# A change to a kernel

A Trainium2 kernel in raw Bass. Each change is traced through the code before it is run; then its result is given, and at the end why.

## The inputs

From the reference program:

~~~python
D_MODEL = 1024
BATCH = 1
SEQ = 256
DEPTH = 1
DEC_BATCH = 8
DEC_SEQ = 4
PAST_LEN = 2048
PAGE_SIZE = 128
D_RNN = D_MODEL
N_GATE_BLOCKS = 8
GATE_BLOCK = D_RNN // N_GATE_BLOCKS
CONV_A_WIDTH = 4
RG_C = 8.0
D_CONF = D_MODEL
CONF_WIDTH = 31
N_EXPERTS = 32
TOP_K = 4
D_EXPERT = D_MODEL
SWIGLU_LIMIT = 7.0
SWIGLU_ALPHA = 1.702
EPS = 1e-6
D_IN = D_RNN + 2 * D_CONF + 2 * D_MODEL
kernel_name = 'hawk_conformer_moe_parallel_step'
_drawn_inputs = setup_inputs
def setup_inputs(seed: int = 0) -> dict:
    key = jax.random.key(seed)
    ks = jax.random.split(key, 40)
    f32 = jnp.float32
    nrm = lambda k, shape, s: jax.random.normal(k, shape, f32) * s
    L = DEPTH
    lam_u = jax.random.uniform(ks[10], (L, D_RNN), f32, minval=0.9, maxval=0.999)
    lam_s = lam_u ** (1.0 / RG_C)
    return {
        'x_prompt': nrm(ks[0], (BATCH, SEQ, D_MODEL), 1.0),
        'x_sample': nrm(ks[1], (DEC_BATCH, DEC_SEQ, D_MODEL), 1.0),
        'state_conv_a': nrm(ks[2], (L, DEC_BATCH, CONV_A_WIDTH - 1, D_RNN), 1.0),
        'state_h': nrm(ks[3], (L, DEC_BATCH, D_RNN), 0.5),
        'state_conf': nrm(ks[4], (L, DEC_BATCH, CONF_WIDTH - 1, D_CONF), 0.5),
        'g_mix': 1.0 + nrm(ks[5], (L, D_MODEL), 0.02),
        'w_in': nrm(ks[6], (L, D_MODEL, D_IN), D_MODEL ** -0.5),
        'w_conv_a': nrm(ks[7], (L, CONV_A_WIDTH, D_RNN), CONV_A_WIDTH ** -0.5),
        'b_conv_a': nrm(ks[8], (L, D_RNN), 0.02),
        'w_rg_a': nrm(ks[9], (L, N_GATE_BLOCKS, GATE_BLOCK, GATE_BLOCK), GATE_BLOCK ** -0.5),
        'b_rg_a': nrm(ks[11], (L, D_RNN), 0.02),
        'w_rg_x': nrm(ks[12], (L, N_GATE_BLOCKS, GATE_BLOCK, GATE_BLOCK), GATE_BLOCK ** -0.5),
        'b_rg_x': nrm(ks[13], (L, D_RNN), 0.02),
        'rg_lambda': jnp.log(lam_s) - jnp.log1p(-lam_s),
        'w_conf_dw': nrm(ks[14], (L, CONF_WIDTH, D_CONF), CONF_WIDTH ** -0.5),
        'b_conf_dw': nrm(ks[15], (L, D_CONF), 0.02),
        'g_conf_ln': 1.0 + nrm(ks[16], (L, D_CONF), 0.02),
        'b_conf_ln': nrm(ks[17], (L, D_CONF), 0.02),
        'w_conf_pw': nrm(ks[18], (L, D_CONF, D_MODEL), D_CONF ** -0.5),
        'b_conf_pw': nrm(ks[19], (L, D_MODEL), 0.02),
        'w_out': nrm(ks[20], (L, D_MODEL, D_MODEL), D_MODEL ** -0.5),
        'g_ffn': 1.0 + nrm(ks[21], (L, D_MODEL), 0.02),
        'w_router': nrm(ks[22], (L, D_MODEL, N_EXPERTS), D_MODEL ** -0.5),
        'b_router': nrm(ks[23], (L, N_EXPERTS), 0.01),
        'w_gate': nrm(ks[24], (L, N_EXPERTS, D_MODEL, D_EXPERT), D_MODEL ** -0.5),
        'b_gate': nrm(ks[25], (L, N_EXPERTS, D_EXPERT), 0.02),
        'w_up': nrm(ks[26], (L, N_EXPERTS, D_MODEL, D_EXPERT), D_MODEL ** -0.5),
        'b_up': nrm(ks[27], (L, N_EXPERTS, D_EXPERT), 0.02),
        'w_down': nrm(ks[28], (L, N_EXPERTS, D_EXPERT, D_MODEL), D_EXPERT ** -0.5),
        'b_down': nrm(ks[29], (L, N_EXPERTS, D_MODEL), 0.02),
        'g_final': 1.0 + nrm(ks[30], (D_MODEL,), 0.02),
    }
def setup_inputs(seed=0):
    import zlib
    import numpy as np
    out = dict(_drawn_inputs(seed))
    spreads = {}
    factors = {'b_rg_a': 12.833,
     'b_conf_ln': 3.131,
     'b_router': 3.109,
     'b_gate': 6.605,
     'b_up': 8.0,
     'b_down': 6.285,
     'g_final': 21.28,
     'b_rg_x': 5.056}
    for name, (base, spread) in spreads.items():
        noise = np.random.default_rng([zlib.crc32(name.encode()), seed]).standard_normal(out[name].shape)
        drawn = base * np.exp(spread * noise) if base else spread * noise
        out[name] = __import__('jax').numpy.asarray(drawn.astype(out[name].dtype))
    for name, factor in factors.items():
        out[name] = (out[name] * factor).astype(out[name].dtype)
    return out
~~~

## The kernel

This version passes the check below. Parts that the changes do not touch are left out, as marked.

~~~python
from contextlib import ExitStack
import numpy as np
import concourse.bass as bass
from concourse import mybir
from concourse.alu_op_type import AluOpType as ALU
ACT = mybir.ActivationFunctionType
F32 = mybir.dt.float32
BF16 = mybir.dt.bfloat16
I32 = mybir.dt.int32
AX_X = mybir.AxisListType.X
P = 128
D = 1024
NT = D // P
T_P = 256
SEQS, STEPS = 8, 4
T_S = SEQS * STEPS
T = T_P + T_S
TILES = 3
T_PAD = TILES * P
KA, KC = 4, 31
HA, HC = KA - 1, KC - 1
E = 32
CAP = 64
EPS = 1e-6
RG_C = 8.0
LIMIT, ALPHA = 7.0, 1.702
W_DW, W_CA, B_CA, B_RA, B_RX, LAM, B_DW, G_LN, B_LN, B_PW = 0, 31, 35, 36, 37, 38, 39, 40, 41, 42
N_PAR = 43
SLOTS = 6
KQ = NT // 2
# ... lines 31 to 36 stand in the diff
OUT_BANKS = (BK_OUT, BK_GU, BK_SEL)
def mixer_jobs():
    jobs = [(f"hn{k}", "v") for k in range(NT)]
    for c in range(NT):
        jobs += [(f"va{c}", "a"), (f"vb{c}", "a")]
        if c == 0:
            jobs += [("par", "v")]
        if c == 1:
            jobs += [("sta", "a")] + [(f"stc{i}", "a") for i in range(4)]
    jobs += [(f"xa{c}", "a") for c in range(NT)]
    jobs += [(f"ga{c}", "a") for c in range(4)]
    jobs += [(f"ga{c}", "a") for c in range(4, NT)]
    jobs += [("gb0", "a"), ("gb1", "a"), ("mean", "v")]
    jobs += [(f"gb{c}", "a") for c in (2, 3, 4)]
    jobs += [("var", "v")]
    for c in range(NT):
        if c == 3:
            jobs += [("gb5", "a")] + [(f"st{h}", "a") for h in range(2)]
        jobs += [(f"r{c}", "a"), (f"i{c}", "a")]
    jobs += [("gb6", "a"), ("gb7", "a")]
    jobs += [(f"pw{c}", "v") for c in range(NT)]
    jobs += [(f"ho{h}", "a") for h in range(2)]
    jobs += [(n, "v") for n in ("out2", "out00", "ht2a", "ht2b", "out01", "logits2", "ht0a", "ht0b", "out10", "logits0",
                                "ht1a", "out11", "ht1b", "logits1", "rank")]
    return jobs
JOBS = mixer_jobs()
JOB = {name: j for j, (name, _) in enumerate(JOBS)}
def emptied_before(j, who):
    return sum(w == who for _, w in JOBS[:j + 1])
def build(nc, A, O):
    with ExitStack() as ctx:
        def sb(name, shape, dt=F32):
            return ctx.enter_context(nc.sbuf_tensor(name, shape, dt))
        def sem(name):
            return ctx.enter_context(nc.semaphore(name))
# ... lines 72 to 81 left out
        slot_no = sb("slot_no", [P, CAP])
        bias_rows = sb("bias_rows", [P, E], BF16)
# ... lines 84 to 96 left out
        rank = sb("rank", [P, TILES, E])
        rnk2 = sb("rnk2", [P, TILES, E])
        counts = sb("counts", [P, E + 1], I32)
        cntf = sb("cntf", [P, E + 1])
        WS = 21504
        ws = sb("ws", [P, WS])
# ... lines 103 to 155 left out
        x_e = take(2 * NT * CAP).rearrange("p (k b s) -> p k b s", b=2, k=NT)
        hid_t_w = take(2 * NT * CAP)
# ... lines 158 to 167 left out
        sel = take(2 * TILES * CAP // 2).bitcast(BF16).rearrange("p (i b s) -> p i b s", b=2, i=TILES)
        sel_w_w = take(TILES * 2 * CAP)
# ... lines 170 to 173 left out
        pick = take(2 * 2 * CAP // 2).bitcast(BF16).rearrange("p (b m s) -> p b m s", b=2, m=2)
        early_down = [w_rg_w[:, 0:D], w_rg_w[:, D:2 * D], ws[:, SLOT + D:SLOT + 2 * D], st_rows[:, :]]
        early_down += [spare[:, k * D:(k + 1) * D] for k in range(4)]
        ps = ctx.enter_context(nc.psum_tensor("ps", [P, 8, 512], F32))
# ... lines 178 to 180 left out
        inv_ps = ps[:, BANKS, 0:T]
# ... lines 182 to 186 left out
        s_gain = sem("g_mix_loaded")
# ... lines 188 to 200 left out
        empt_v = sem("psum_emptied_by_vector")
# ... lines 202 to 220 left out
        s_vsum = sem("tiles_summed")
        s_vsq = sem("squares_summed_over_tiles")
        s_lam = sem("decay_exponent_ready")
        s_lexp = sem("decay_exponential_ready")
        s_sp = sem("decay_scales_ready")
        s_aw = sem("decay_and_tanh_ready")
        s_w = sem("tanh_used")
        s_rtt = sem("root_of_tanh_ready")
        s_hs = sem("states_ready")
        s_ln = sem("layer_norm_ready")
        s_sil = sem("silu_gate_ready")
        s_s = sem("silu_ready")
        s_m = sem("merged_ready")
        s_rep = sem("sample_rows_repeated")
        s_hn = sem("h_factor_ready")
        s_split = sem("h_parts_cast")
        s_rest = sem("h_rest_ready")
        s_low = sem("h_low_parts_ready")
        s_selp = sem("first_pair_selections_ready")
        s_raw = sem("raw_parts_cast")
        s_rawr = sem("raw_rests_ready")
# ... lines 242 to 248 stand in the diff
        s_cnt = sem("counts_ready")
        s_sel = sem("selections_ready")
        s_selw = sem("weighted_selections_ready")
        s_pick = sem("gate_up_bias_picks_ready")
        s_pickd = sem("down_bias_picks_ready")
        s_xg = sem("piece_inputs_gathered")
        s_xe = sem("piece_inputs_in_sbuf")
        s_gc = sem("gate_clamped")
        s_uc = sem("up_clamped")
        s_gu0 = sem("first_gate_up_complete")
        s_dearly = sem("early_down_complete")
        s_last = sem("last_rows_landed")
        s_sig = sem("gate_sigmoid_ready")
        s_prod = sem("gate_up_product_ready")
        s_hid = sem("hidden_ready")
        s_htp = sem("hidden_turned")
        s_hts = sem("hidden_t_in_sbuf")
        s_stp = sem("selection_turned")
        s_sts = sem("selection_t_in_sbuf")
        s_y = sem("piece_output_in_sbuf")
        s_sc = sem("output_spread_to_tokens")
# ... lines 270 to 288 left out
        def cols(t):
            return slice(t // KQ * 512 + t % KQ, (t // KQ + 1) * 512, KQ)
# ... lines 291 to 296 left out
        def later(e, n):
            return 2 if type(e) is not int or e > n else 0
        def gu_chunk(e, q):
            return 6 * e - 3 + q - later(e, EARLY + 1)
        def d_chunk(e, q):
            return 6 * e + 7 + q - later(e, EARLY) - (4 if type(e) is int and e == E - 1 else 0)
# ... lines 303 to 307 left out
        def landed_by(m0, e=0):
# ... lines 309 to 311 left out
            apart = 16 if type(m0) is int and m0 >= N_CHUNKS and slot_of(m0) in (slot_of(N_CHUNKS - 2), slot_of(N_CHUNKS - 1)) else 0
# ... lines 313 to 315 left out
        EV = lambda name: emptied_before(JOB[name], "v")
# ... lines 317 to 319 left out
        def longest(eng):
            eng.wait_ge(s_cnt, 1)
            return eng.value_load(counts[0:1, E:E + 1], min_val=0, max_val=T)
        def more_pieces(eng, most, piece, before=None, after=None):
            with eng.If(most > CAP):
                done = eng.alloc_register("pieces_done")
                eng.reg_mov(done, 0)
                with eng.Fori(1, -(-T // CAP)) as r:
                    if before is not None:
                        before(r)
                    with eng.Fori(0, E) as e:
                        count = eng.value_load(counts[0:1, bass.ds(e, 1)], min_val=0, max_val=T)
                        with eng.If(count > r * CAP):
                            piece(e, eng.snap(done), r)
                            eng.reg_add(done, done, 1)
                if after is not None:
                    after()
        with nc.Block() as block:
            @block.sync
            def _(sp):
                for i in range(2):
                    sp.dma_start(acc[:, i, :], A["x_prompt"][0, i * P:(i + 1) * P, :]).then_inc(s_x[i], 16)
                for n in range(MIX_CHUNKS):
# ... lines 343 to 347 left out
                    if n == 4:
# ... lines 349 to 351 left out
                                     A["w_router"][0].rearrange("(q p k) e -> p q k e", q=2, k=KQ)).then_inc(s_rt, 16)
                        sp.dma_start(b_rt[:], A["b_router"].to_broadcast([P, E])).then_inc(s_rt, 16)
                        sp.dma_start(g_ffn[:].rearrange("p (q k) -> p q k", q=2),
                                     A["g_ffn"][0].rearrange("(q p k) -> p q k", q=2, k=KQ)).then_inc(s_rt, 16)
                    if n >= SLOTS:
                        sp.wait_ge(filled, JOB[LAST_FILL[n - SLOTS]] + 1)
                    for h in range(2):
                        if n < 10:
                            c = w_in_cols(n, h)
                            dst = slot_half(n, h).rearrange("p (k n) -> p k n", k=NT)
                            sp.dma_start(dst, w_in[:, :, c:c + 256]).then_inc(s_va if n + h == 0 else landed[n % SLOTS], 16)
                        elif n < 12:
                            k = 4 * (n - 10) + 2 * h
                            dst = slot_half(n, h).rearrange("p (k n) -> p k n", k=2)
                            sp.dma_start(dst, w_pw[:, k:k + 2, :]).then_inc(landed[n % SLOTS], 16)
                        else:
                            dst = slot_half(n, h).rearrange("p (k n) -> p k n", k=4)
                            cols = slice((n - 12) * 512, (n - 11) * 512)
                            sp.dma_start(dst, w_out[:, 4 * h:4 * h + 4, cols]).then_inc(landed[n % SLOTS], 16)
                def load(e, m, slot, kind, q):
                    if type(m) is int and m < SLOTS:
# ... lines 373 to 378 stand in the diff
                    m = q - 1 if e == 0 else gu_chunk(e, q)
                    load(e, m, slot_of(m), "gu", q)
                load_gu(0, 1)
                def load_early(k):
                    sp.dma_start(early_down[k], w_down[EARLY, k // KQ, :, k % KQ * D:(k % KQ + 1) * D]).then_inc(s_early, 16)
                sp.wait_ge(empt_a, EA("st1"))
                sp.dma_start(flat(O[4][0]), st_rows[0:HC, :]).then_inc(s_st, 16)
                for s in range(SEQS):
                    sp.dma_start(O[7][0][s, HC - STEPS:, :], st_rows[R_VS + s * STEPS:R_VS + (s + 1) * STEPS, :]).then_inc(s_st, 16)
                sp.dma_start(flat(O[2][0]), st_rows[R_XP:R_XS, :]).then_inc(s_st, 16)
                sp.dma_start(flat(O[5][0]), st_rows[R_XS:N_NEW, :]).then_inc(s_st, 16)
                sp.wait_ge(filled, JOB["i7"] + 1)
                for k in range(2):
                    load_early(k)
                sp.wait_ge(s_st, N_ST)
                load_early(3)
                load_gu(0, 2)
                sp.wait_ge(filled, JOB["gb7"] + 1)
                sp.wait_ge(s_hs, 1)
                for h in range(2):
                    sp.dma_start(spare[:, h * HALF:(h + 1) * HALF],
# ... lines 400 to 420 left out
                with sp.Fori(EARLY + 2, E) as e:
                    for q in range(4):
                        load(e, gu_chunk(e, q), slot_of(gu_chunk(EARLY + 2, q)), "gu", q)
# ... lines 424 to 433 left out
                def load_piece(e, n, r):
                    for q in range(6):
                        load(e, N_CHUNKS + 6 * n + q, slot_of(N_CHUNKS + q), "gu" if q < 4 else "d", q % 4)
# ... lines 437 to 443 left out
            def _(pool):
# ... lines 445 to 454 left out
                pool.iota(slot_no[:], [[1, CAP]], base=1, channel_multiplier=0,
                          allow_small_or_imprecise_dtypes=True).then_inc(s_const, 1)
                pool.wait_ge(s_const, 5)
                pool.tensor_tensor(cntf[:, 0:E], ident[:, 0:E], ident[:, E:2 * E], ALU.add).then_inc(s_seed, 1)
                pool.wait_ge(s_seed, 3)
                pool.tensor_tensor(bias_rows[:], cntf[:, 0:E], ident[:, 2 * E:3 * E], ALU.add).then_inc(s_const, 1)
# ... lines 461 to 464 left out
                pool.wait_ge(empt_v, EV("hn7"))
# ... lines 466 to 484 left out
                for c in range(0, NT, 2):
# ... lines 486 to 492 left out
                    if c == 0:
                        pool.wait_ge(empt_v, EV("par"))
# ... lines 495 to 498 left out
                    for cc in (c, c + 1):
                        pool.wait_ge(s_v, 2 * cc + 2)
                        v = vx[:, cc, HC + T_P:].rearrange("p (s t) -> p s t", s=SEQS)
                        w = par[:, cc, W_DW:W_DW + KC].unsqueeze(1).to_broadcast([P, SEQS, KC])
# ... lines 503 to 537 left out
                pool.dma_start(g_fin, A["g_final"].rearrange("(a d) -> a d", a=1).to_broadcast([P, D])).then_inc(s_gfin, 16)
                pool.wait_ge(s_store, N_STORES)
            @block.scalar
            def _(act):
                act.dma_start(acc[0:T_S, 2, :], flat(A["x_sample"])).then_inc(s_x[2], 16)
                act.dma_start(g_mix[:], A["g_mix"][0].rearrange("(p k) -> p k", k=NT)).then_inc(s_gain, 16)
# ... lines 544 to 563 left out
                act.copy(inv_all, inv_ps).then_inc(s_inv_sb, 1)
# ... lines 565 to 600 left out
                act.wait_ge(empt_v, EV("mean"))
# ... lines 602 to 604 left out
                act.wait_ge(empt_v, EV("var"))
# ... lines 606 to 654 left out
                for n, i in enumerate((2, 0)):
                    if i == 2:
                        act.wait_ge(s_rep, 1)
                    else:
                        act.wait_ge(empt_v, EV("out01"))
# ... lines 660 to 663 left out
                def half(c):
                    return slice(c * 512, (c + 1) * 512)
# ... lines 666 to 672 left out
                act.wait_ge(empt_v, EV("out10"))
# ... lines 674 to 676 left out
                act.wait_ge(empt_v, EV("out11"))
# ... lines 678 to 699 left out
                def sigmoid(k):
                    act.wait_ge(s_gc, k + 1)
                    if not (type(k) is int and k == 0):
                        act.wait_ge(s_hid, k)
                    act.activation(sig_e, g_e, ACT.Sigmoid, scale=ALPHA).then_inc(s_sig, 1)
                def selection(g):
                    act.wait_ge(s_stp, g + 1)
                    act.copy(sel_t, ps[:, BK_SEL, 0:T_PAD]).then_inc(s_sts, 1)
                def output(k, d, last_chunk, bk=BK_D):
                    if type(k) is int and k == EARLY:
# ... lines 710 to 712 left out
                    for h in range(2):
                        ins = act.copy(y_e[d * CAP:(d + 1) * CAP, h * 512:(h + 1) * 512], ps[h * CAP:(h + 1) * CAP, bk, :])
# ... lines 715 to 720 left out
                def expert(e, b, pair):
# ... lines 722 to 725 left out
                    if type(e) is not int or e < E - 1:
# ... lines 727 to 738 left out
                def last_output(c, halves, done):
                    act.wait_ge(used, d_chunk(E - 1, c) + 1)
                    for h in halves:
                        ins = act.copy(y_e[CAP:2 * CAP, c * 512 + h * 256:c * 512 + (h + 1) * 256],
                                       ps[h * CAP:(h + 1) * CAP, (BK_X, BK_D)[c], 0:256])
# ... lines 744 to 781 left out
            def _(pe):
                def fill(name):
                    j = JOB[name]
                    if j >= BANKS:
                        if emptied_before(j - BANKS, "a"):
                            pe.wait_ge(empt_a, emptied_before(j - BANKS, "a"))
                        if emptied_before(j - BANKS, "v"):
                            pe.wait_ge(empt_v, emptied_before(j - BANKS, "v"))
# ... lines 790 to 804 left out
                for i in range(TILES):
                    n = min(P, T - i * P)
                    ins = nc.tensor.matmul(inv_ps[:, i * P:i * P + n], ones[0:n, :], inv_diag[0:n, i, 0:n], start=True, stop=True)
# ... lines 808 to 812 left out
                def w_in_job(name, n, h, i):
                    w = slot_half(n, h).rearrange("p (k n) -> p k n", k=NT)
                    z = fill(name)
                    for k in range(NT):
                        if name == "va0":
                            pe.wait_ge(empt_v, EV(f"hn{k}"))
# ... lines 819 to 922 left out
                def logits_half(i, h, z):
                    pe.wait_ge(empt_v, EV(f"ht{i}{'ab'[h]}"))
# ... lines 925 to 951 left out
                for h in range(2):
                    turn_h(0, h, (empt_v, EV(f"out0{h}")))
# ... lines 954 to 957 left out
                for k in range(NT):
                    if k == NT // 2:
                        turn_h(1, 0, (empt_v, EV("out10")))
# ... lines 961 to 965 left out
                turn_h(1, 1, (empt_v, EV("out11")))
                keep_warm(fill("rank"), 2)
                logits_half(1, 1, z).then_inc(filled, 1)
                z = fill("rank")
# ... lines 970 to 978 left out
                def slot_factors(z):
# ... lines 980 to 982 left out
                    nc.tensor.matmul(z, ones_h[0:T_S, :], sel[0:T_S, 2].rearrange("p b s -> p (b s)"),
                                     start=False, stop=True).then_inc(s_fac, 1)
                def gather_half(bk, half):
                    for n in range(4):
                        t = 4 * half + n
                        z = ps[:, bk, n * 2 * CAP:(n + 1) * 2 * CAP]
                        for s in range(3):
                            for i in range(2):
                                nc.tensor.matmul(z, h_split[:, s, i, cols(t)], sel[:, i].rearrange("p b s -> p (b s)"),
                                                 start=(s == 0 and i == 0), stop=False)
                        ins = nc.tensor.matmul(z, h_rows[:, cols(t)], sel[:, 2].rearrange("p b s -> p (b s)"),
                                               start=False, stop=True)
                    ins.then_inc(s_xg, 1)
                def gather(k, b):
                    pe.wait_ge(s_sel, k - 1)
                    pe.wait_ge(s_xe, k)
                    for t in range(NT):
                        z = ps[:, BK_X, t * CAP:(t + 1) * CAP]
# ... lines 1001 to 1006 left out
                def gather_pair(e, half):
                    if half == 0:
                        pe.wait_ge(s_sel, e)
                        if type(e) is int and e == 2:
# ... lines 1011 to 1014 left out
                    gather_half(BK_X, half)
                def gate_up_bias(k, b, m, bk=BK_GU):
                    if m == 0:
                        pe.wait_ge(s_pick, k + 1)
                    if not (type(k) is int and k < 2):
                        pe.wait_ge((s_gc, s_uc)[m], k)
                    for h in range(2):
                        nc.tensor.matmul(ps[h * CAP:(h + 1) * CAP, bk + m, :], pick[:, b, 0, :],
                                         bias[:, m, h * 512:(h + 1) * 512], start=True, stop=False)
                def gate_up_rows(b, q, w, last=False, bk=BK_GU):
                    w = w.rearrange("p (k n) -> p k n", k=KQ)
                    for t in range(KQ):
                        for h in range(2):
                            ins = nc.tensor.matmul(ps[h * CAP:(h + 1) * CAP, bk + q // 2, :], x_e[:, KQ * (q % 2) + t, b, :],
                                                   w[:, t, h * 512:(h + 1) * 512], start=False, stop=(last and t == KQ - 1))
                    return ins
                def gate_up_chunk(b, q, slot, fill, bk=BK_GU, last=None):
                    pe.wait_ge(landed[slot], fill)
                    gate_up_rows(b, q, ring[:, slot, :], q % 2 == 1 if last is None else last, bk).then_inc(used, 1)
                def gate_up(k, b, slots, fills, spread=None, early_waits=None, paired=True):
                    gate_up_bias(k, b, 0)
                    pe.wait_ge(s_xe, k + (2 - b if paired else 1))
                    for q in range(4):
                        if q == 2:
                            gate_up_bias(k, b, 1)
                        gate_up_chunk(b, q, slots[q], fills[q])
                        if spread is not None and q < TILES:
# ... lines 1042 to 1044 left out
                def turn_selection(k, g):
                    pe.wait_ge(s_selw, k + 1)
                    if not (type(g) is int and g == 0):
                        pe.wait_ge(s_sts, g)
                    for i in range(TILES):
                        ins = turn(ps[:, BK_SEL, i * P:(i + 1) * P], sel_w[:, i].rearrange("p d s -> p (d s)"))
                    ins.then_inc(s_stp, 1)
                def hidden_ready(k):
                    pe.wait_ge(s_hid, k + 1)
                    if not (type(k) is int and k == 0):
# ... lines 1055 to 1059 left out
                def down_bias(k, b, bk=BK_D):
                    pe.wait_ge(s_hts, k + 1)
                    pe.wait_ge(s_pickd, k + 1)
                    if not (type(k) is int and k == 0):
# ... lines 1064 to 1067 left out
                    for h in range(2):
                        nc.tensor.matmul(ps[h * CAP:(h + 1) * CAP, bk, :], pick[:, b, 1, :],
                                         bias[:, 2, h * 512:(h + 1) * 512], start=True, stop=False)
                def down_rows(b, k0, rows, bk=BK_D):
                    for k, w in enumerate(rows, k0):
                        for h in range(2):
                            ins = nc.tensor.matmul(ps[h * CAP:(h + 1) * CAP, bk, :], hid_t[:, b, k % KQ, k // KQ, :],
# ... lines 1075 to 1079 left out
                def down(k, b, slots, fills, gathered=None):
                    for q in range(2):
                        if gathered is not None:
# ... lines 1083 to 1085 left out
                        down_chunk(b, q, slots[q], fills[q])
                def spread_tile(k, g, i, rows=P, bk=None):
# ... lines 1088 to 1090 left out
                    if bk is None:
                        bk = BK_OUT
                        if not (type(g) is int and g == 0 and i == 0):
# ... lines 1094 to 1096 left out
                            ins = nc.tensor.matmul(ps[:, bk + h, :], sel_t[0:rows, i * P:(i + 1) * P],
                                                   y_e[0:rows, h * 512:(h + 1) * 512], start=True, stop=True)
                    else:
                        for c in range(4):
                            ins = nc.tensor.matmul(ps[c * T_S:(c + 1) * T_S, bk, 0:256], sel_t[:, 2 * P:T],
                                                   y_e[:, c * 256:(c + 1) * 256], start=True, stop=True)
                    ins.then_inc(s_sc, 1)
                def slots_from(m0, n):
                    return [slot_of(m0 + q) for q in range(n)]
                def fills_from(m0, n, e=0):
                    return [landed_by(m0 + q, e) for q in range(n)]
                assert JOB["rank"] % BANKS not in (BK_X, BK_SEL)
                pe.wait_ge(empt_v, EV("logits1"))
                pe.wait_ge(s_btab, 3)
                keep_warm(ps[:, BK_X, :], 4)
                pe.wait_ge(s_selp, 1)
                pe.wait_ge(s_invb, 4)
                slot_factors(inv_ps[:, 0:2 * CAP])
                pe.wait_ge(s_split, 2 * (TILES - 1))
                pe.wait_ge(s_low, TILES - 1)
                pe.wait_ge(s_raw, 4)
# ... lines 1118 to 1133 stand in the diff
                pe.wait_ge(s_first, 32)
                gate_up_rows(0, 0, first_gu, True).then_inc(s_gu0, 1)
                for q in range(1, 4):
                    gate_up_chunk(1, q, slots[3 + q], fills[3 + q], BK_OUT)
                hidden_ready(0)
                turn_hidden(0)
                down(0, 0, slots_from(d_chunk(0, 0), 2), fills_from(d_chunk(0, 0), 2), 2)
                def ring_place(chunk, e, n, since):
                    if type(e) is int:
                        return slots_from(chunk(e, 0), n), fills_from(chunk(e, 0), n)
                    first = EARLY + 2 if chunk is gu_chunk else EARLY + 1
                    return slots_from(chunk(first, 0), n), fills_from(chunk(first, 0), n, since)
                def expert(e, b, pair, since=None):
                    gate_up(e, b, *ring_place(gu_chunk, e, 4, since),
                            (lambda i: spread_tile(e - 2, pair - 1, i)) if b else None,
                            (lambda: hidden_ready(e - 1)) if b else None)
                    if b == 0:
                        hidden_ready(e - 1)
                        turn_selection(e - 1, pair - 1)
                    turn_hidden(e - 1)
                    if type(e) is not int or e < E - 1:
                        if type(e) is int and e - 1 == EARLY:
# ... lines 1156 to 1171 left out
                slots, fills = ring_place(d_chunk, E - 2, 2, None)
                down_bias(E - 2, 0)
                down_chunk(0, 0, slots[0], fills[0])
# ... lines 1175 to 1177 left out
                down_chunk(0, 1, slots[1], fills[1])
                slots, fills = ring_place(d_chunk, E - 1, 2, None)
                last_ps = (BK_X, BK_D)
                def last_down(c, q):
                    w = ring[:, slots[c], q * HALF:(q + 1) * HALF].rearrange("p (k n) -> p k n", k=KQ)
                    for k in range(KQ):
                        for h in range(2):
                            ins = nc.tensor.matmul(ps[h * CAP:(h + 1) * CAP, last_ps[c], 0:256], hid_t[:, 1, k, q, :],
                                                   w[:, k, h * 256:(h + 1) * 256], start=False, stop=(q == 1 and k == KQ - 1))
                    return ins
                def last_bias(c):
                    for h in range(2):
                        at = c * 512 + h * 256
                        nc.tensor.matmul(ps[h * CAP:(h + 1) * CAP, last_ps[c], 0:256], pick[:, 1, 1, :],
# ... lines 1192 to 1224 left out
                def piece(e, n, r):
# ... lines 1226 to 1233 left out
                    for i in range(TILES):
                        spread_tile(k, g, i, rows=CAP)
                more_pieces(pe, most, piece)
            @block.vector
            def _(dve):
                steps = [0]
                def link(ins):
                    steps[0] += 1
                    ins.then_inc(ord_v, 1)
                    dve.wait_ge(ord_v, steps[0])
                def full(name):
                    dve.wait_ge(filled, JOB[name] + 1)
                    return bank(JOB[name])
# ... lines 1247 to 1256 left out
                def inverse(i, n, sums):
                    m = sums + 3 + i
                    dve.wait_ge(s_root, n if n <= TILES else n + 1)
                    link(V.reciprocal(stat[:, m + 6:m + 7], stat[:, m + 3:m + 4]))
# ... lines 1261 to 1268 left out
                dve.wait_ge(s_gain, 16)
                dve.wait_ge(s_inv_sb, 1)
                for k in range(NT):
                    V.scalar_tensor_tensor(hn[:, k, :], full(f"hn{k}")[:, 0:T], g_mix[:, k:k + 1], inv_all, ALU.mult,
                                           ALU.mult).then_inc(empt_v, 1)
                V.tensor_copy(par[:].rearrange("p c n -> p (c n)"), full("par")[:, 0:NT * N_PAR]).then_inc(empt_v, 1)
                dve.wait_ge(empt_v, EV("par"))
# ... lines 1276 to 1278 left out
                link(V.tensor_scalar(lamw[:, 2, :], lamw[:, 1, :], 2.0, None, ALU.add))
                link(V.reciprocal(lamw[:, 3, :], lamw[:, 2, :]))
                link(V.tensor_tensor(lamw[:, 2, :], lamw[:, 1, :], lamw[:, 3, :], ALU.mult))
                link(V.tensor_tensor(lamw[:, 3, :], lamw[:, 2, :], lamw[:, 2, :], ALU.mult))
                link(V.tensor_scalar(lamw[:, 0, :], lamw[:, 3, :], 1.0 / 17, None, ALU.mult))
                for n in (15, 13, 11, 9, 7, 5, 3):
                    link(V.scalar_tensor_tensor(lamw[:, 0, :], lamw[:, 0, :], 1.0 / n, lamw[:, 3, :], ALU.add, ALU.mult))
                link(V.scalar_tensor_tensor(lamw[:, 0, :], lamw[:, 0, :], 1.0, lamw[:, 2, :], ALU.add, ALU.mult))
                link(V.tensor_scalar(lamw[:, 1, :], lam, -1.0, 0.0, ALU.mult, ALU.max))
                link(V.scalar_tensor_tensor(lamw[:, 2, :], lamw[:, 0, :], 2.0, lamw[:, 1, :], ALU.mult, ALU.add))
# ... lines 1289 to 1308 left out
                with dve.Fori(0, NT // 2) as half:
# ... lines 1310 to 1312 left out
                    for j in range(KC):
                        past = 0
                        if j == KC // 2:
                            dve.wait_ge(s_tap, c + 2)
                            for n in range(2):
                                V.tensor_reduce(vc[:, c + n, T_P:].rearrange("p (s t) -> p s t", s=SEQS),
                                                taps_s[:, n], AX_X, ALU.add).then_inc(s_conv, 1)
# ... lines 1320 to 1339 left out
                mean = full("mean")[:, 0:T].unsqueeze(1).to_broadcast([P, NT, T])
                V.tensor_tensor(vc[:, :, :], vc[:, :, :], mean, ALU.subtract).then_inc(empt_v, 1)
# ... lines 1342 to 1347 left out
                V.tensor_scalar(sg[:, 0, :], full("var")[:, 0:T], EPS, None, ALU.add).then_inc(empt_v, 1)
                convolve_a(6)
                dve.wait_ge(s_root, TILES + 1)
                link(V.reciprocal(sg[:, 0, :], sg[:, 1, :]))
                inv = sg[:, 0, :].unsqueeze(1).to_broadcast([P, NT, T])
                V.tensor_tensor(vc[:, :, :], vc[:, :, :], inv, ALU.mult).then_inc(s_ln, 1)
                dve.wait_ge(s_ln, 1)
                for c in range(NT):
                    dve.wait_ge(s_sil, c + 1)
                    link(V.tensor_scalar(vc[:, c, :], vc[:, c, :], par[:, c, G_LN:G_LN + 1], par[:, c, B_LN:B_LN + 1],
                                         ALU.mult, ALU.add))
                    V.tensor_tensor(vc[:, c, :], vc[:, c, :], silu[c], ALU.mult).then_inc(s_s, 1)
                for h in range(2):
                    k = slice(4 * h, 4 * h + 4)
                    dve.wait_ge(empt_a, EA(f"i{4 * h + 3}"))
                    dve.wait_ge(s_xc, 8 * KA * (h + 1))
                    link(V.tensor_tensor(ig[:, k, :], ig[:, k, :], xc[:, k, :], ALU.mult))
                for h in range(2):
                    k = slice(4 * h, 4 * h + 4)
                    dve.wait_ge(s_aw, 4 * h + 4)
                    V.scalar_tensor_tensor(xc[:, k, :], aa[:, k, :], 1.0, rt[:, k, :], ALU.add, ALU.mult).then_inc(s_w, 1)
                    link(V.scalar_tensor_tensor(ig[:, k, :], aa[:, k, :], 1.0, ig[:, k, :], ALU.add, ALU.mult))
                    dve.wait_ge(s_w, h + 1)
                    link(V.tensor_scalar(aa[:, k, :], xc[:, k, :], -1.0, 1.0, ALU.mult, ALU.add))
                for h in range(2):
                    k = slice(4 * h, 4 * h + 4)
                    dve.wait_ge(s_rtt, h + 1)
                    link(V.tensor_tensor(ig[:, k, :], ig[:, k, :], rt[:, k, :], ALU.mult))
                first = slice(T_P, T, STEPS)
                link(V.tensor_tensor(h0[:], h0[:], aa[:, :, first], ALU.mult))
                link(V.tensor_tensor(ig[:, :, first], ig[:, :, first], h0[:], ALU.add))
                V.memset(aa[:, :, first], 0.0)
                link(V.memset(aa[:, :, 0:1], 0.0))
                V.tensor_tensor_scan(xc_w, xa_w[:, 0:TW], ig_w, 0.0, ALU.mult, ALU.add).then_inc(s_hs, 1)
                dve.wait_ge(s_hs, 1)
                link(V.tensor_tensor(gate_a[:, :, :], gate_a[:, :, :], xc[:, :, :], ALU.mult))
                for c in range(NT):
                    V.scalar_tensor_tensor(mt[:, c, :], full(f"pw{c}")[:, 0:T], par[:, c, B_PW:B_PW + 1], gate_b[:, c, :],
                                           ALU.add, ALU.mult).then_inc(empt_v, 1)
                    dve.wait_ge(empt_v, EV(f"pw{c}"))
# ... lines 1388 to 1390 left out
                def complete(i, halves=(0, 1)):
                    if i == 2:
                        z = full("out2")
# ... lines 1394 to 1396 left out
                        ins.then_inc(empt_v, 1)
                        return
                    for h in halves:
                        a = acc[:, i, h * 512:(h + 1) * 512]
                        V.tensor_tensor(a, full(f"out{i}{h}"), a, ALU.add).then_inc(empt_v, 1)
                def repeat_samples():
                    dve.wait_ge(empt_v, EV("out2"))
# ... lines 1404 to 1409 left out
                def take_turned(i, h):
                    z = full(f"ht{i}{'ab'[h]}")[:, :].rearrange("p (k t) -> p k t", k=4)
                    V.tensor_copy(h_cm[:, 4 * h:4 * h + 4, i * P:(i + 1) * P], z).then_inc(empt_v, 1)
# ... lines 1413 to 1430 left out
                def choose(n, i):
                    dve.wait_ge(s_hn, n + 1)
                    V.scalar_tensor_tensor(lg[:, i, 0:E], full(f"logits{i}")[:, 0:E], stat[:, 21 + i:22 + i], b_rt[:], ALU.mult,
                                           ALU.add).then_inc(empt_v, 1)
                    dve.wait_ge(empt_v, EV(f"logits{i}"))
                    link(V.max(top[:, i, :], lg[:, i, :]))
                    link(V.memset(top[:, i, 4:8], -3.0e38))
                    link(V.match_replace(lgr[:, i, :], top[:, i, :], lg[:, i, :], 3.0e38))
                    V.tensor_scalar(mask_h[:, i, :], lgr[:, i, 0:E], 3.0e38, None, ALU.is_equal).then_inc(s_mask, 1)
                    V.tensor_scalar(stat[:, i:i + 1], top[:, i, 0:1], -1.0, None, ALU.mult).then_inc(s_neg, 1)
                dve.wait_ge(s_rt, 48)
                V.tensor_tensor(w_rt[:], w_rt[:], g_ffn[:, :].unsqueeze(2).to_broadcast([P, NT, E]), ALU.mult)
                V.tensor_copy(tri_s[0:T_S, :].rearrange("p (g t) -> p g t", g=4),
                              tri[0:T_S, 0:T_S].unsqueeze(1).to_broadcast([T_S, 4, T_S]))
                dve.wait_ge(s_store, N_STORES)
                def half(c):
                    return slice(c * 512, (c + 1) * 512)
                def raw_rest(c):
                    dve.wait_ge(s_raw, 2 * c + 1)
                    dve.wait_ge(s_low, TILES - 1)
                    V.tensor_tensor(h_rest[:, half(c)], acc[:, 1, half(c)], h_split[:, 0, 1, half(c)],
                                    ALU.subtract).then_inc(s_rawr, 1)
                def raw_low(c):
# ... lines 1454 to 1459 stand in the diff
                mean_square(2, TILES + 1, 12)
                h_factor(0, 2)
                for h in range(2):
                    take_turned(2, h)
                rest(0, 2)
                complete(0, (1,))
                choose(0, 2)
                mean_square(0, TILES + 2, 12)
                h_factor(1, 0)
                low(0, 2)
                for h in range(2):
                    take_turned(0, h)
                rest(1, 0)
                low(1, 0)
                complete(1, (0,))
                choose(1, 0)
                raw_rest(0)
# ... lines 1477 to 1482 stand in the diff
                raw_rest(1)
                h_factor(2, 1)
                choose(2, 1)
                raw_low(1)
                z = full("rank")
                zr = z[:, 0:TILES * E].rearrange("p (i e) -> p i e", i=TILES)
                dve.wait_ge(s_mask, TILES)
                link(V.scalar_tensor_tensor(rank[:, :, :], zr, 1.0, mask_h[:, :, :], ALU.add, ALU.mult))
                V.tensor_tensor(sel[:, :, :, :],
                                slot_no[:, :].unsqueeze(1).unsqueeze(1).to_broadcast([P, TILES, 2, CAP]),
                                rank[:, :, 0:2].unsqueeze(3).to_broadcast([P, TILES, 2, CAP]), ALU.is_equal).then_inc(s_selp, 1)
                def select(e, b, ranks):
# ... lines 1495 to 1502 stand in the diff
                    for i in range(TILES):
                        ins = V.tensor_scalar(sel_w[:, i, d, :], slot_no[:, :], ranks[:, i, bass.ds(e, 1)],
                                              comb[:, i, bass.ds(e, 1)], ALU.is_equal, ALU.mult)
                    ins.then_inc(s_selw, 1)
                    V.tensor_copy(pick[:, d, 1, :], bias_rows[:, bass.ds(e, 1)].to_broadcast([P, CAP])).then_inc(s_pickd, 1)
                gains = g_ffn[:, :].unsqueeze(2).to_broadcast([P, NT, CAP])
                gains_pair = g_ffn[:, :].unsqueeze(2).to_broadcast([P, NT, 2 * CAP])
                def take_inputs(k, b):
                    dve.wait_ge(s_xg, k + 1)
                    z = ps[:, BK_X, :].rearrange("p (k s) -> p k s", k=NT)
                    V.tensor_tensor(x_e[:, :, b, :], z, gains, ALU.mult).then_inc(s_xe, 1)
                def take_pair(e, half):
                    dve.wait_ge(s_xg, e + (half + 1))
                    z = ps[:, BK_X, :].rearrange("p (k s) -> p k s", k=4)
                    ks = slice(4 * half, 4 * half + 4)
                    V.tensor_tensor(x_e[:, ks].rearrange("p k b s -> p k (b s)"), z, gains_pair[:, ks, :],
                                    ALU.mult).then_inc(s_xe, 1)
                def pair_ps(m, k):
                    bk = BK_OUT if type(k) is int and k == 1 else BK_GU
                    return ps[:, bk + m, :]
                def clamp_gate(k, last_chunk):
                    if type(k) is int and k == 0:
# ... lines 1525 to 1529 left out
                def clamp_up(k, last_chunk):
                    if not (type(k) is int and k == 0):
                        dve.wait_ge(used, last_chunk + 1)
                    V.tensor_scalar(u_e, pair_ps(1, k), LIMIT, -LIMIT, ALU.min, ALU.max).then_inc(s_uc, 1)
                def hidden(k):
                    dve.wait_ge(s_uc, k + 1)
                    dve.wait_ge(s_gc, k + 1)
                    if not (type(k) is int and k == 0):
                        dve.wait_ge(s_htp, k)
                    V.scalar_tensor_tensor(hid, u_e, 1.0, g_e, ALU.add, ALU.mult).then_inc(s_prod, 1)
                    dve.wait_ge(s_prod, k + 1)
                    dve.wait_ge(s_sig, k + 1)
                    V.tensor_tensor(hid, hid, sig_e, ALU.mult).then_inc(s_hid, 1)
                def add_tile(g, i, bk=BK_OUT, whole=False):
                    dve.wait_ge(s_sc, TILES * g + (i + 1))
                    if not (type(g) is int and g == 0):
                        dve.wait_ge(s_add, TILES * g + (i - TILES + 1))
                    if i < 2 or whole:
                        ins = V.tensor_tensor(acc[:, i, :], ps[:, bk:bk + 2, :].rearrange("p h n -> p (h n)"),
                                              acc[:, i, :], ALU.add)
                    else:
                        for c in range(4):
                            a = acc[0:T_S, 2, c * 256:(c + 1) * 256]
                            ins = V.tensor_tensor(a, ps[c * T_S:(c + 1) * T_S, bk, 0:256], a, ALU.add)
                    ins.then_inc(s_add, 1)
# ... lines 1555 to 1577 stand in the diff
                take_first(1, 0, BK_SEL)
                rest(2, 1)
                dve.wait_ge(s_exp, TILES)
                link(V.tensor_tensor(comb[:, :, :], comb[:, :, :], mask_h[:, :, :], ALU.mult))
                link(V.tensor_reduce(stat[:, 3:6], comb[:, :, :], AX_X, ALU.add))
                link(V.tensor_scalar(stat[:, 3:6], stat[:, 3:6], 1.0e-30, None, ALU.max))
                link(V.reciprocal(stat[:, 6:9], stat[:, 3:6]))
                for i in range(TILES):
                    ins = V.tensor_scalar(comb[:, i, :], comb[:, i, :], stat[:, 6 + i:7 + i], None, ALU.mult)
                link(ins)
                low(2, 1)
                clamp_gate(0, None)
                clamp_up(0, None)
                hidden(0)
                pick_gate_up(2, 0)
                for b in range(2):
                    select(2 + b, b, rank)
                select_weighted(0, 0, 0, rank)
                def expert(e, b, pair):
                    adds = b == 1 and not (type(pair) is int and pair == 0)
                    if adds:
# ... lines 1599 to 1607 left out
                    if type(e) is not int or e < E - 2:
                        pick_gate_up(e + 2, b)
                        if b == 0:
                            for n in range(2):
                                select(e + (2 + n), n, rank)
                    select_weighted(e, b, pair, rank)
# ... lines 1614 to 1629 left out
                select_weighted(E - 1, 1, E // 2 - 1, rank)
# ... lines 1631 to 1645 left out
                V.tensor_copy(y_e[CAP:2 * CAP, 768:1024], ps[CAP:2 * CAP, BK_D, 0:256]).then_inc(s_yb, 1)
# ... lines 1647 to 1654 left out
                def next_ranks(r):
                    dve.wait_ge(s_cnt, r)
                    V.tensor_scalar(rnk2[:, :, :], rnk2[:, :, :], -float(CAP), None, ALU.add).then_inc(s_cnt, 1)
                def piece(e, n, r):
                    k = E + n
                    dve.wait_ge(s_cnt, r + 1)
                    select(e, 0, rnk2)
                    pick_gate_up(e, 0)
# ... lines 1663 to 1666 left out
                    select_weighted(e, 0, E // 2 + n, rnk2)
# ... lines 1668 to 1689 left out
def kernel(**inputs):
# ... lines 1691 to 1694 left out
    for name in _INS:
        a = np.ascontiguousarray(inputs[name])
        arrays[f"in_{name}"] = a
        given[name] = nc.dram_tensor(f"in_{name}", a.shape, mybir.dt.from_np(a.dtype), kind="ExternalInput").ap()
    outs = [nc.dram_tensor(f"out_{i}", shape, F32, kind="ExternalOutput").ap() for i, shape in enumerate(_OUTS)]
# ... lines 1700 to 1702 left out
~~~

## The check

Each version is built for the chip and then run in the instruction-level simulator with its race detector on. The run must end, and the outputs must be finite and agree with the reference within bounds. A version can fail by a data race, a semaphore race, a deadlock, NaN or inf, wrong values, a read of memory that it has not written, or a refusal by the build. The simulator fills memory that was never written with NaN and refuses most reads of bytes that still belong to an earlier tile. The race detector takes semaphore waits and drains, with what follows from them, as order. Queue order serves between TensorE's matmuls and transposes, except in the row-tile case below; on another engine it does not order a compute instruction's write after an earlier compute instruction's read, whatever the distance. It also counts as data races, when nothing orders them, two engines on one PSUM bank and 32-partition quadrant, reads included; two matmuls from different row tiles of one tiling mode into one bank and quadrant; and two Pool instructions in which different Q7 cores both read or both write the same 16 partitions, the cores being counted from each operand's start partition. A wait on an engine's compute instruction covers its earlier compute instructions. Most reads of SBUF or PSUM bytes last written under another tensor's name are refused, padding included.

## Change 1, to the kernel above

~~~diff
--- before.py
+++ after.py
@@ -31,6 +31,7 @@
 SLOT = 4096
 MIX_CHUNKS = 14
 EARLY = 8
+FIRST_ORDER = (1, 3, 2)
 TILE_ORDER = (2, 0, 1)
 BK_GU, BK_D, BK_X, BK_SEL, BK_HT, BK_OUT = 0, 2, 3, 4, 5, 6
 BANKS = 7
@@ -242,7 +243,7 @@
         s_rawl = sem("raw_low_parts_ready")
         s_invb = sem("factor_parts_spread")
         s_fac = sem("slot_factors_ready")
-        s_gain = sem("slot_gains_ready")
+        s_slotg = sem("slot_gains_ready")
         s_neg = sem("router_shift_ready")
         s_exp = sem("router_exponentials_ready")
         s_mask = sem("mask_ready")
@@ -373,6 +374,8 @@
                         sp.wait_ge(filled, JOB[LAST_FILL[MIX_CHUNKS - SLOTS + m]] + 1)
                     else:
                         sp.wait_ge(used, m - SLOTS + 1)
+                    if kind == "gu" and type(e) is int and e == 0:
+                        q = FIRST_ORDER[q - 1]
                     src = (w_gate, w_up)[q // 2][e, q % 2] if kind == "gu" else w_down[e, q]
                     sp.dma_start(ring[:, slot, :], src).then_inc(landed[slot], 16)
                 def load_gu(e, q):
@@ -1118,16 +1121,16 @@
                 pe.wait_ge(s_rawl, 2)
                 pe.wait_ge(s_zrow, 1)
                 gather_half(BK_X, 1)
-                gather_half(BK_SEL, 0)
                 pe.wait_ge(empt_v, EV("rank"))
                 slots, fills = slots_from(0, 7), fills_from(0, 7)
                 for m in range(2):
                     gate_up_bias(0, 0, m)
                 pe.wait_ge(s_xe, 1)
-                gate_up_chunk(0, 1, slots[0], fills[0], last=False)
+                for n in range(2):
+                    gate_up_chunk(0, FIRST_ORDER[n], slots[n], fills[n], last=False)
+                gather_half(BK_SEL, 0)
                 pe.wait_ge(s_xe, 2)
-                for q in range(2, 4):
-                    gate_up_chunk(0, q, slots[q - 1], fills[q - 1], last=(q == 3))
+                gate_up_chunk(0, FIRST_ORDER[2], slots[2], fills[2], last=True)
                 for m in range(2):
                     gate_up_bias(1, 1, m, BK_OUT)
                 gate_up_chunk(1, 0, slots[3], fills[3], BK_OUT)
@@ -1454,6 +1457,8 @@
                     dve.wait_ge(s_raw, 2 * c + 2)
                     V.tensor_tensor(h_split[:, 2, 1, half(c)], h_rest[:, half(c)], h_split[:, 1, 1, half(c)],
                                     ALU.subtract).then_inc(s_rawl, 1)
+                def pick_gate_up(e, b):
+                    V.tensor_copy(pick[:, b, 0, :], bias_rows[:, bass.ds(e, 1)].to_broadcast([P, CAP])).then_inc(s_pick, 1)
                 complete(2)
                 repeat_samples()
                 complete(0, (0,))
@@ -1477,6 +1482,8 @@
                 take_turned(1, 0)
                 raw_low(0)
                 complete(1, (1,))
+                for k in range(2):
+                    pick_gate_up(k, k)
                 take_turned(1, 1)
                 dve.wait_ge(s_sq, 2 * TILES)
                 V.tensor_scalar(stat[:, 16:17], stat[:, 13:14], stat[:, 9:10], D * EPS, ALU.add, ALU.add).then_inc(s_ms, 1)
@@ -1495,8 +1502,6 @@
                     for i in range(TILES):
                         ins = V.tensor_scalar(sel[:, i, b, :], slot_no[:, :], ranks[:, i, bass.ds(e, 1)], None, ALU.is_equal)
                     ins.then_inc(s_sel, 1)
-                def pick_gate_up(e, b):
-                    V.tensor_copy(pick[:, b, 0, :], bias_rows[:, bass.ds(e, 1)].to_broadcast([P, CAP])).then_inc(s_pick, 1)
                 def select_weighted(e, d, g, ranks):
                     if d == 0 and not (type(g) is int and g == 0):
                         dve.wait_ge(s_stp, g)
@@ -1555,23 +1560,21 @@
                 def add_output(g, whole=False):
                     for i in range(TILES):
                         add_tile(g, i, whole=whole)
-                dve.wait_ge(s_fac, 1)
-                for h in (1, 0):
-                    ks = slice(4 * h, 4 * h + 4)
-                    V.tensor_tensor(x_e[:, ks].rearrange("p k b s -> p k (b s)"),
-                                    inv_ps[:, 0:2 * CAP].unsqueeze(1).to_broadcast([P, 4, 2 * CAP]), gains_pair[:, ks, :],
-                                    ALU.mult).then_inc(s_gain, 1)
-                for k in range(2):
-                    pick_gate_up(k, k)
                 z = full("rank")
                 link(V.tensor_copy(cntf[:, 0:E], z[:, TILES * E:(TILES + 1) * E]))
                 link(V.tensor_reduce(cntf[:, E:E + 1], cntf[:, 0:E], AX_X, ALU.max))
                 V.tensor_copy(counts[:, :], cntf[:, :]).then_inc(s_cnt, 1)
                 V.tensor_copy(rnk2[:, :, :], rank[:, :, :]).then_inc(empt_v, 1)
                 dve.wait_ge(empt_v, EV("rank"))
+                dve.wait_ge(s_fac, 1)
+                for h in (1, 0):
+                    ks = slice(4 * h, 4 * h + 4)
+                    V.tensor_tensor(x_e[:, ks].rearrange("p k b s -> p k (b s)"),
+                                    inv_ps[:, 0:2 * CAP].unsqueeze(1).to_broadcast([P, 4, 2 * CAP]), gains_pair[:, ks, :],
+                                    ALU.mult).then_inc(s_slotg, 1)
                 def take_first(n, h, bk):
                     dve.wait_ge(s_xg, n + 1)
-                    dve.wait_ge(s_gain, n + 1)
+                    dve.wait_ge(s_slotg, n + 1)
                     x = x_e[:, 4 * h:4 * h + 4].rearrange("p k b s -> p k (b s)")
                     V.tensor_tensor(x, ps[:, bk, :].rearrange("p (k s) -> p k s", k=4), x, ALU.mult).then_inc(s_xe, 1)
                 take_first(0, 1, BK_X)
~~~

### Trace

1. The hunks in order.
 - Adds the constant `FIRST_ORDER = (1, 3, 2)`.
 - Renames the second `s_gain` to `s_slotg`.
 - SP `load`: for int e == 0 and kind "gu", q is remapped (ring slots 2 to 4).
 - PE: `gather_half(BK_SEL, 0)` moves behind two expert-0 chunks. The chunks run 1, 3, 2.
 - DVE: `pick_gate_up` is defined earlier, and both first calls come after `complete(1, (1,))` (`pick`, `s_pick`).
 - DVE: the old definition is removed.
 - DVE: the `s_fac` wait and the gains writes (`x_e`, bank 7) move behind the counts and `empt_v` of rank. `take_first` waits on `s_slotg`.

2. Names. Before, `s_gain` was bound twice, so the g_mix DMA (+16) and the gains writes (+1 each) met on the later semaphore. Now `act.dma_start(g_mix...)...then_inc(s_gain, 16)` and `dve.wait_ge(s_gain, 16)` use `g_mix_loaded`. That DMA's 16 is the full count, which the Trainium skill's DMA page says means all the data has landed. `s_slotg` goes 1, 2 from DVE alone. The number of semaphores is unchanged.

3. Was an order lost with the gains? Formerly, `dve.wait_ge(empt_v, EV("rank"))` followed the gains writes and covered them. It now precedes them. `take_first(0, 1, BK_X)` waits `s_slotg` >= 1, which is the h = 1 write of k 4..7, and it reads and rewrites exactly k 4..7. `take_first(1, 0, BK_SEL)` waits 2, which is h = 0, k 0..3. The old shared semaphore already stood at 16 and would not have ordered this; the renamed one does.

4. SP loads. `m = q - 1` is computed in `load_gu` before the remap. (0,1): m=0, q=1, `w_gate[0,1]`. (0,2): m=1, q=3, `w_up[0,1]`. (0,3): m=2, q=2, `w_up[0,0]`. Would q = 0 index `FIRST_ORDER[-1]`? That would need m = -1. Chunk 0 instead comes from `first_gu`, guarded by `s_first`. In pieces e is a loop value, so there is no remap. The lines holding the (0,3) call are left out.

5. PE side. n=0: chunk 1 from `slots[0]`; n=1: chunk 3 from `slots[1]`; then chunk 2 from `slots[2]`. These match step 4. `used` reaches 1, 2, 3 in chunk-number order, so SP's `used` waits keep their meaning, and each `landed` wait names its own slot and fill.

6. Which x_e rows are read? `gate_up_rows` takes `KQ * (q % 2) + t`. Chunks 1 and 3 read k 4..7, and chunks 2 and 0 read k 0..3. `gather_half(BK_X, 1)` produces t 4..7, and `take_first(0, 1, ...)` raises `s_xe` to 1, enough for both early chunks. Moving chunk 2 there instead would have read unready rows, but the order puts it after `s_xe` >= 2.

7. Accumulation. Bank 0 (BK_GU): bias start, chunk 1, then chunk 0 with last=True. Bank 1: bias start, chunk 3 last=False, chunk 2 last=True. The stop falls on the final one in both. The two h halves are partitions 0..63 and 64..127, in separate quadrants. The gather's start flags fall in bank 5 between them. By the Trainium skill's PSUM page, a first matmul clears bits only in its own bank and written quadrants, so the open sums in banks 0 and 1 survive.

8. Is there a cycle between PE and DVE? PE: slot_factors (`s_fac`), gather bank 4 (`s_xg` 1), wait rank emptied, biases (`s_pick` 1), wait `s_xe` 1, two chunks, gather bank 5 (`s_xg` 2), wait `s_xe` 2. DVE: selp, rank evacuated, wait `s_fac`, gains, wait `s_xg` 1, `s_xe` 1, wait `s_xg` 2, `s_xe` 2. DVE needs nothing from PE between rank's fill and `s_fac`, and slot_factors needs no rank evacuation. The picks now come before all of it. Chunk 3 in `slots[1]` waits for mixer fills, `s_st`, and `filled` of i7 on SP, none produced by the later gather. The chain advances.

9. PSUM banks. Counting JOBS: hn 8, columns with par and states 22 (30), xa 38, ga 46, gb0/gb1/mean 49, gb2..4 52, var 53, the r/i group with gb5 and st 72, gb6/gb7 74, pw 82, ho 84. So out2 = 84, out11 = 95 (bank 4), ht1b = 96 (bank 5), logits1 = 97 (bank 6), rank = 98 (bank 0). The bias into bank 0 is held by `empt_v` of rank, whose increment on the rnk2 copy covers the earlier cntf read of z. Bank 5's last reader is `take_turned(1, 1)`, covered by the logits1 wait.

10. Bank 7. The gains read `inv_ps` later than before. `gate_up_bias(1, 1, m, BK_OUT)` writes banks 6 and 7 after `s_xe` 2, which comes after both gains reads. Chunks 1 and 3 touch only banks 0 and 1 while DVE reads 4 or 7. The bank-5 gather runs beside DVE on bank 4 at most. No shared bank appears.

11. DVE neighbours. The `cntf` copy and reduce are linked, so `counts` reads settled data. `rnk2` reads `rank` after its link. The gains operands are `inv_ps` (bank 7, fp32), one PSUM input, and `gains_pair`, in SBUF: unchanged and legal.

12. The moved picks. Who wrote `bias_rows`? Pool did, early, before its tap work; DVE's `dve.wait_ge(s_tap, c + 2)` in the convolution loop lies behind it and before the new place, so the read is ordered provided the increment is Pool's, whose line is left out. The source is SBUF and bf16. `s_pick` still reaches 1 and 2 in order, and the third pick (2,0) comes after `hidden(0)`, behind `s_gu0`, which covers the k=0 bias matmuls reading `pick[:, 0, 0]`.

13. Does `pick` lie on bytes still in use at its earlier write? It comes from `take`, whose offsets and resets are left out. Passed by then: `s_store` at N_STORES, and `full("out11")`, so all matmuls on `mt` and w_out are complete. Among the data still live are `h_cm`, the splits, and the router data. The splits are read by gathers running while `pick` is already live, so they cannot share its bytes. For `h_cm` and the ACT scratch the deciding lines are absent; nothing printed shows an overlap.

14. Weighing. The order, indices, stops, and waits agree on every printed line. The riskiest new access is the early `pick` write, in space whose placement is unprinted; its predecessors are mostly closed by `full("out11")`, and an overlap with a live buffer would be a race or give wrong values. The gains write to `x_e` is closed by `dve.wait_ge(s_slotg, n + 1)`. The forecast is a pass.

Verdict before the run: it passes the check (chance of passing: 86 in 100).

### Result

The version passed the check. It also gave the right result on a Trainium2 chip.

## Why change 1 passed

A near version failed with a data race:

~~~text
RaceCondition: Single-core race (core 0)
READ(ws) without proper synchronization with prior op WRITE(ws) which is DVE instruction #482, but this READ is only synchronized with DVE instructions through #481.
Prior Instruction I-5325 : DVE TensorTensor wait:S[slot_factors_ready]>=1 out=[dt.float32@ws_set+11264:[[21504, 128], [1, 512]]] in=[dt.float32@ps_set+3584:[[4096, 128], [0, 4], [1, 128]], dt.float32@g_ffn_c_set+4:[[8, 128], [1, 4], [0, 128]]] op=AluOpType.mult  update:S[slot_gains_ready]++1
[cut]
~~~

From that version to this one:

~~~diff
--- before.py
+++ after.py
@@ -244,5 +244,5 @@
         s_invb = sem("factor_parts_spread")
         s_fac = sem("slot_factors_ready")
-        s_gain = sem("slot_gains_ready")
+        s_slotg = sem("slot_gains_ready")
         s_neg = sem("router_shift_ready")
         s_exp = sem("router_exponentials_ready")
@@ -1572,8 +1572,8 @@
                     V.tensor_tensor(x_e[:, ks].rearrange("p k b s -> p k (b s)"),
                                     inv_ps[:, 0:2 * CAP].unsqueeze(1).to_broadcast([P, 4, 2 * CAP]), gains_pair[:, ks, :],
-                                    ALU.mult).then_inc(s_gain, 1)
+                                    ALU.mult).then_inc(s_slotg, 1)
                 def take_first(n, h, bk):
                     dve.wait_ge(s_xg, n + 1)
-                    dve.wait_ge(s_gain, n + 1)
+                    dve.wait_ge(s_slotg, n + 1)
                     x = x_e[:, 4 * h:4 * h + 4].rearrange("p k b s -> p k (b s)")
                     V.tensor_tensor(x, ps[:, bk, :].rearrange("p (k s) -> p k s", k=4), x, ALU.mult).then_inc(s_xe, 1)
~~~

The easiest break is the gains move. The gains writes fill `x_e`, and `take_first` reads and rewrites the same bytes on DVE. In the passing kernel `dve.wait_ge(empt_v, EV("rank"))` came after the gains writes and covered them. Now that wait comes before them, so for `take_first(0, 1, BK_X)` only `dve.wait_ge(s_slotg, n + 1)` orders the pair.

The near version kept `s_gain`. Python's later binding put the g_mix DMA's 16 and the gains increments on one semaphore, `slot_gains_ready`. DVE had already met `dve.wait_ge(s_gain, 16)`, so a wait for 1 or 2 held nothing back. Its message names I-5325, a DVE write (#482) with input `g_ffn_c_set+4`, that is k 4..7, the h = 1 gains write. The unnamed READ, synchronized only through #481, is likely in `take_first(0, 1, BK_X)`.

With the rename, `s_slotg` starts at 0 and counts only the two gains writes. Value 1 covers k 4..7 and value 2 covers k 0..3.

The deciding rule is from the message and the check's description: a wait or drain gives order, DVE queue position does not. The Trainium skill's VectorE page agrees that DVE's DRAIN does not make a same-engine read after write safe.

The reordered chunks hold too: 1 and 3 read only k 4..7, ready at `s_xe` 1.

The trace in hindsight. The forecast was right; step 3 decided it and gives the near version's cause.

False on banks, since the constants set BK_X = 3 and BK_SEL = 4:
- Step 7, "fall in bank 5": 4.
- Step 8, "gather bank 4" and "gather bank 5": 3 and 4.
- Step 9, "Bank 5's last reader is": true of bank 5, but the wrong bank to check. The gather's bank 4 last held out11 (job 95), read by `complete(1, (1,))`, still covered by the logits1 wait.
- Step 10, "while DVE reads 4 or 7" and "beside DVE on bank 4 at most": after `s_xe` 1 the gains reads and the bank 3 read are over, and DVE waits for `s_xg` 2.

The conclusions survive. Step 12 (`s_tap` increments, `s_gu0` wait) and step 13 (placement of `pick`) rested on left-out lines; the clean run settles both doubts.

To carry over. When same-engine DVE writes move behind a wait that used to cover them, find the wait that now orders their reader. Check that its semaphore variable is not bound twice and already raised by another producer, here a DMA's 16.
